# Transformer layer with windowed attention, gated recurrence, cross-attention and SiLU-gated feed-forward

A Trainium2 kernel in Tile, and a series of changes to it. Each change is traced through the code, then its result is given.

The kernel runs one transformer layer over 2048 tokens of width 1024: a mixing stage, cross-attention whose weights `fold_cross` combines in advance, and a gated feed-forward network. Operands of the large products are split into an F32R `hi` and a remainder `lo`, and three matmuls per pair add up in PSUM. `phases` works through jobs made of blocks: a block of kind "s" takes seven product steps and one of kind "p" takes four, while `half` loads resident operands into "row" tiles and queues their splits in `pending`, and `streamed` loads and splits the other operand. Tile hands out slots per tag and places all semaphores. `behind()` adds edges that put a split after the newest scalar and vector instructions recorded by `mark`.

## The inputs

The reference program's inputs, by name, type and shape:

~~~text
x: float32 [1, 2048, 1024]
mem: float32 [1, 256, 1024]
w_in: float32 [1, 1024, 2816]
sinks: float32 [1, 8]
hgrn_lb: float32 [2, 512]
hgrn_onorm: float32 [1, 128]
w_out: float32 [1, 1024, 1024]
g_mix_pre: float32 [1, 1024]
g_mix_post: float32 [1, 1024]
g_mem: float32 [1, 1024]
g_x_pre: float32 [1, 1024]
g_x_post: float32 [1, 1024]
wq_x: float32 [1, 1024, 1024]
wk_x: float32 [1, 1024, 1024]
wv_x: float32 [1, 1024, 1024]
wo_x: float32 [1, 1024, 1024]
g_ffn_pre: float32 [1, 1024]
g_ffn_post: float32 [1, 1024]
w_gate: float32 [1, 1024, 2816]
w_up: float32 [1, 1024, 2816]
w_down: float32 [1, 2816, 1024]
~~~

## The kernel

This version passes the check below. Parts that the changes do not touch are left out, as marked.

~~~python
import contextlib
import itertools
import numpy as np
import concourse.bacc as _bacc
import concourse.bass as bass
import concourse.tile as tile
from concourse import bass_utils, mybir
from concourse.masks import make_identity
F32 = mybir.dt.float32
F32R = mybir.dt.float32r
I32 = mybir.dt.int32
AF = mybir.ActivationFunctionType
ALU = mybir.AluOpType
AX = mybir.AxisListType
P = 128
T = 2048
D = 1024
M = 256
DIN = 2816
DFF = 2816
KT = D // P
NFF = DFF // P
NB = 2
TB = T // NB
NPB = TB // P
NT = T // P
EPS = 1e-6
BIG = 1e30
C_KA, C_VA, C_QH, C_FH, C_IH, C_GH = 512, 640, 768, 1280, 1792, 2304
def f32(ap):
    return ap.bitcast(F32)
def tc_pool(tc, name):
    return tc.tile_pool(name=name, bufs=2, space=bass.MemoryType.PSUM, reuse_waits="tile")
FOUR = {k: (k, 2) for k in "gtsh"}
MOST = dict(g=("m", 6), t=("m", 6), s=("s", 2), h=("s", 2))
class Layer:
    def __init__(self, tc, I, out):
        self.tc = tc
        self.nc = tc.nc
        self.I = I
        self.out = out
    def small(self, role, w=1):
        self._n += 1
        return self.sm.tile([P, w], F32, tag=role, name=f"{role}_{self._n}")
    def io_tile(self, tag):
        self._n += 1
        return self.io.tile([P, D], F32, tag=tag, name=f"{tag}_{self._n}", bufs=3 if tag == "x" else 2)
    def banks(self, at, name, **bufs):
        self.psum = at.enter_context(tc_pool(self.tc, name))
        self.kinds = bufs
    def bank(self, kind):
        self._n += 1
        tag, bufs = self.kinds[kind]
        return self.psum.tile([P, 512], F32, tag=tag, name=f"ps{tag}_{self._n}", bufs=bufs)
    def load(self, dst, src):
        self.nc.sync.dma_start(dst, src)
    def store(self, dst, src):
        self.nc.sync.dma_start(dst, src)
    def gain_tile(self):
        self._n += 1
        return self.gp.tile([P, D], F32, tag="g", name=f"g_{self._n}")
    def extra_tile(self):
        self._n += 1
        return self.st_pool.tile([P, D], F32, tag="extra", name=f"extra_{self._n}", bufs=1)
    def gain(self, ap):
        g = self.gain_tile()
        self.load(g, ap[0:1, :].broadcast_to([P, D]))
        return g
    def rstd(self, parts, n, role):
        nc = self.nc
        v = self.small(role + "_v")
        if len(parts) == 2:
            nc.gpsimd.tensor_scalar(v, parts[0], parts[1], 1.0 / n, ALU.add, ALU.mult)
            w = self.small(role + "_w")
            nc.gpsimd.tensor_scalar(w, v, EPS, None, ALU.add)
            v = w
        else:
            nc.gpsimd.tensor_scalar(v, parts[0], 1.0 / n, EPS, ALU.mult, ALU.add)
        r = self.small(role + "_r")
        nc.gpsimd.tensor_tensor(r, v, self.mhalf[:, 0:1], ALU.pow)
        return r
    def pre_norm(self, h, g, in_place=False):
        nc = self.nc
        u = self.io_tile("u")
# ... lines 85 to 91 left out
    def transpose_split(self, u, hi_of, lo_of, kinds="sh"):
        nc = self.nc
        for q in range(2):
# ... lines 95 to 99 left out
            nc.scalar.activation(hi_of(q), pv, AF.Copy)
            nc.vector.tensor_tensor(lo_of(q), pv, f32(hi_of(q)), ALU.subtract)
    def raw_tile(self):
        self._n += 1
        return self.wp.tile([P, D], F32, tag="raw", name=f"raw_{self._n}", bufs=3)
    def split_tiles(self):
        self._n += 1
        hi = self.wp.tile([P, D], F32R, tag="hi", name=f"whi_{self._n}", bufs=2)
        lo = self.wp.tile([P, D], F32R, tag="lo", name=f"wlo_{self._n}", bufs=2)
        return hi, lo
    def split(self, raw, hi, lo, engine="P"):
        self.split2(raw, hi, lo, engine)
    def wcols(self, w, c0, engine="P"):
        raw = self.raw_tile()
        self.load(raw.rearrange("p (k c) -> p k c", k=KT), w[:, c0:c0 + P].rearrange("(k p) c -> p k c", p=P))
        hi, lo = self.split_tiles()
        self.split(raw, hi, lo, engine)
        return (hi.rearrange("p (k c) -> p k c", k=KT), lo.rearrange("p (k c) -> p k c", k=KT))
    def mm3(self, ps, pairs):
        nc = self.nc
        n = len(pairs)
        for i, ((ah, al), (bh, bl)) in enumerate(pairs):
            nc.tensor.matmul(ps, ah, bh, start=(i == 0), stop=False)
            nc.tensor.matmul(ps, ah, bl, start=False, stop=False)
            nc.tensor.matmul(ps, al, bh, start=False, stop=(i == n - 1))
    def run(self):
        tc, nc, I = self.tc, self.nc, self.I
# ... lines 127 to 140 left out
        with (
            tc.tile_pool(name="cst", bufs=1) as self.cst,
            tc.tile_pool(name="sm", bufs=3, **kw) as self.sm,
            tc.tile_pool(name="edge", bufs=1, side="right") as edge,
        ):
            self.consts()
            for pool in (self.cst, edge):
                nc.gpsimd.memset(pool.tile([P, 24], F32, name="pad"), 0.0)
            with (
                tc.tile_pool(name="gp", bufs=1, **kw) as self.gp,
                tc.tile_pool(name="big", bufs=4, **kw) as self.big,
            ):
                self.mix()
    def mix(self):
        tc, I = self.tc, self.I
        kw = dict(reuse_waits="tile")
        with contextlib.ExitStack() as left:
            def pool(name, at, **k):
                return at.enter_context(tc.tile_pool(name=name, bufs=1, **k, **kw))
            self.mc = pool("mc", left)
            self.r_x = self.cst.tile([P, NT], F32, name="r_x")
            with (
                tc.tile_pool(name="t1", bufs=3, **kw) as self.ts,
                tc.tile_pool(name="t2", bufs=3, **kw) as self.tb,
                tc.tile_pool(name="s1", bufs=2, side="right", **kw) as self.st_pool,
# ... lines 166 to 174 left out
            with tc.tile_pool(name="sw", bufs=1, side="right", **kw) as self.sw:
# ... lines 176 to 192 left out
            with tc.tile_pool(name="xp", bufs=1, side="right", **kw) as self.xp:
# ... lines 194 to 197 left out
                for _ in range(8):
                    next(phases)
                for _ in fold:
                    pass
            left.close()
            with (
                tc.tile_pool(name="t3", bufs=3, **kw) as self.ts,
                tc.tile_pool(name="t4", bufs=3, **kw) as self.tb,
                tc.tile_pool(name="s3", bufs=2, side="right", **kw) as self.st_pool,
# ... lines 207 to 212 left out
    def consts(self):
        nc = self.nc
        self.ident = self.cst.tile([P, P], F32, name="ident")
        make_identity(nc, self.ident)
        self.mhalf = self.cst.tile([P, 8], F32, name="mhalf")
        nc.vector.memset(self.mhalf, -0.5)
    def fold_cross(self):
        nc, ph = self.nc, self.xp
        gx = ph.tile([P, KT], F32, name="gx")
        self.load(gx, self.I["g_x_pre"].rearrange("r (k p) -> p (r k)", p=P))
        nc.vector.tensor_scalar_mul(gx, gx, float(M) ** -0.5)
        g = self.gain(self.I["g_mem"])
        mT = [ph.tile([P, KT, M], F32R, name=f"mT{i}") for i in range(2)]
        raw_tile, split_tiles = self.raw_tile, self.split_tiles
        def projected(w):
            dst = [ph.tile([P, KT, M], F32R, tag=f"kv{i}", name=f"kv{i}_{self._n}") for i in range(2)]
            for j in range(KT):
                wh, wl = self.wcols(w, j * P, "A")
                ps = self.bank("sh"[j % 2])[:, :M]
                self.mm3(ps, [((wh[:, k, :], wl[:, k, :]), (mT[0][:, k, :], mT[1][:, k, :])) for k in range(KT)])
                nc.scalar.activation(dst[0][:, j, :], ps, AF.Copy)
                nc.vector.tensor_tensor(dst[1][:, j, :], ps, f32(dst[0][:, j, :]), ALU.subtract)
                yield dst
        for t in range(M // P):
            m = raw_tile()
            self.load(m, self.I["mem"][t * P:(t + 1) * P, :])
            u = self.pre_norm(m, g)
            self.transpose_split(u, lambda q: mT[0][:, 4 * q:4 * q + 4, t * P:(t + 1) * P],
                                 lambda q: mT[1][:, 4 * q:4 * q + 4, t * P:(t + 1) * P])
        for kT in projected(self.I["wk_x"]):
            yield
        for d in range(KT):
# ... lines 245 to 248 left out
            tl = tl.rearrange("p (k c) -> p k c", k=KT)
            self.transpose_split(wq, lambda q: th[:, 4 * q:4 * q + 4, :], lambda q: tl[:, 4 * q:4 * q + 4, :])
            o = self.io_tile("x")
            for q in range(2):
# ... lines 253 to 263 left out
        for h in range(4):
            banks = [[self.bank(k) for k in "sh"] for _ in range(2)]
            for i in range(2):
                j = 2 * h + i
                raw = raw_tile()
                self.load(raw, self.I["wo_x"][j * P:(j + 1) * P, :])
                wh, wl = split_tiles()
                self.split(raw, wh, wl, "A")
                for mt in range(2):
                    ms = slice(mt * P, (mt + 1) * P)
                    ah, al = vT[0][:, j, ms], vT[1][:, j, ms]
                    for q in range(2):
                        sl = slice(q * 512, (q + 1) * 512)
                        nc.tensor.matmul(banks[mt][q], ah, wh[:, sl], start=(i == 0), stop=False)
                        nc.tensor.matmul(banks[mt][q], ah, wl[:, sl], start=False, stop=False)
                        nc.tensor.matmul(banks[mt][q], al, wh[:, sl], start=False, stop=(i == 1))
                if i == 0:
                    yield
# ... lines 282 to 287 left out
    def mix_consts(self):
        nc, ph = self.nc, self.mc
        I = self.I
        lb = ph.tile([P, 2, 4], F32, name="lb")
        self.load(lb, I["hgrn_lb"].rearrange("r (h p) -> p r h", p=P))
        d = self.small("mc", 4)
        nc.gpsimd.tensor_tensor(d, lb[:, 0, :], lb[:, 1, :], ALU.subtract)
        t = self.small("mc", 4)
        nc.scalar.activation(t, d, AF.Tanh, scale=0.5)
        self.fa = ph.tile([P, 4], F32, name="fa")
        self.fb = ph.tile([P, 4], F32, name="fb")
        nc.vector.tensor_scalar(self.fa, t, 0.25, 0.75, ALU.mult, ALU.add)
        nc.vector.tensor_scalar(self.fb, t, -0.25, 0.25, ALU.mult, ALU.add)
        self.sink = ph.tile([P, 8], F32, name="sink")
        self.load(self.sink, I["sinks"][0:1, :].broadcast_to([P, 8]))
        self.nsink = ph.tile([P, 8], F32, name="nsink")
        nc.vector.tensor_scalar_mul(self.nsink, self.sink, -1.0)
        on = ph.tile([P, 1], F32, name="on_raw")
        self.load(on, I["hgrn_onorm"].rearrange("r p -> p r"))
        self.onorm = ph.tile([P, 1], F32, name="onorm")
        nc.vector.tensor_scalar_mul(self.onorm, on, 0.5)
        self.reset = ph.tile([P, 8, 64], F32, name="reset")
        nc.vector.memset(self.reset, 1.0)
        nc.vector.memset(self.reset[:, :, 0:1], 0.0)
        self.dl = ph.tile([P, 4, T // 64 + 1], F32, name="dl")
        nc.vector.memset(self.dl[:, :, 0:1], 0.0)
        self.G = ph.tile([P, NT, 4, 2], F32, name="G")
        self.G1 = ph.tile([P, NT, 4], F32, name="G1")
    def zero_tiles(self):
        nc, ph = self.nc, self.hg
        self.wmask = self.sw.tile([P, M], F32, name="wmask")
# ... lines 319 to 321 left out
        cm = self.io.tile([P, P], F32, tag="u", name="cm", bufs=2)
# ... lines 323 to 325 left out
        self.cmask = ph.tile([P, P], I32, name="cmask")
        nc.vector.tensor_copy(self.cmask, cm)
        self.atz = []
        for i in range(2):
            a = ph.tile([P, 4, P], F32, name=f"atz{i}")
# ... lines 331 to 333 left out
        self.W = ph.tile([P, 4, P], F32, tag="W", name="W0", bufs=3)
        nc.gpsimd.memset(self.W, 0.0)
    ORDER = [(4, 5), (0, 1), (2, 3)] + [(10 + h, 6 + h) for h in range(4)] + [(c, c + 1) for c in range(14, 22, 2)]
    def pair_tile(self):
        self._n += 1
        return self.st_pool.tile([P, 2, D], F32, tag="pair", name=f"pair_{self._n}", bufs=5)
# ... lines 340 to 345 left out
    def in_first(self):
        nc, I = self.nc, self.I
        stage = []
        def x_loads(s, tiles):
            if tiles[0] == 0:
                stage.append(self.tb.tile([P, 4, D], F32, tag="T", name=f"x0_{s}", bufs=3))
# ... lines 352 to 356 left out
        junk = self.tb.tile([P, 4, D], F32, tag="T", name="x0_j", bufs=3)
# ... lines 358 to 370 left out
        def copied(s, i, banks):
            for q in range(2):
                nc.scalar.activation(raw[q, s][:, :, i * P:(i + 1) * P], banks[q], AF.Copy)
        def parts(s, i, q):
            o = slice(i * P, (i + 1) * P)
            return T[key[q, s]][:, 0, :, o], T[key[q, s]][:, 1, :, o]
# ... lines 377 to 383 left out
        def later(i):
            banks = flipped(1, i, "sh")
            copied(1, i, banks)
            for q in range(2):
                self.split2(raw[q, 1][:, :, i * P:(i + 1) * P], *parts(1, i, q), "P")
# ... lines 389 to 392 left out
        for q in range(2):
            for s in range(2):
                T[key[q, s]] = self.big.tile([P, 2, 4, 512], F32R, tag="big", name=f"u0_{q}{s}")
        second = {}
        def fetch():
            for s in range(2):
                for q in range(2):
                    r = self.pair_tile().rearrange("p a d -> p (a d)").rearrange("p (k t) -> p k t", k=4)
                    self.load(r, self.un_d[4 * q:4 * q + 4, :, s * 512:(s + 1) * 512].rearrange("k p t -> p k t"))
                    second[q, s] = r
                    yield
# ... lines 404 to 429 left out
        for s in range(2):
            u.append([])
            for q in range(2):
                self._n += 1
                t = self.big.tile([P, 2, 4, 512], F32R, tag="big", name=f"u1_{q}{s}")
# ... lines 435 to 439 left out
    def in_block(self, ca, cb, beside, get, between):
        nc, w = self.nc, self.I["w_in"]
        z, x = [], []
        def load(t, j):
            if between and j:
                between()
            for i, c in enumerate((ca, cb)):
                self.load(t[:, :, i * P:(i + 1) * P], w[j * 512:(j + 1) * 512, c * P:(c + 1) * P]
                          .rearrange("(k p) c -> p k c", p=P))
        def stream(kind):
            for n in beside:
                t = self.pair_tile()
# ... lines 452 to 456 left out
        def out(i, j, a, b):
# ... lines 458 to 471 left out
            else:
                self._n += 1
                t = self.st_pool.tile([P, 512], F32, tag="part", name=f"th_{self._n}", bufs=3)
                nc.scalar.activation(t, a, AF.Tanh, scale=0.5)
                nc.vector.scalar_tensor_tensor(zs, t, 1.0, a, ALU.add, ALU.mult)
        def after():
            for n, p in x:
                self.normed(p[:, 0, :], p[:, 1, :])
            c0 = ca * P
            if C_FH <= c0 < C_IH:
                e = self.pair_tile()
                self.decays(0, (c0 - C_FH) // P, z[0][:, 0, :], e[:, 0, :], e[:, 1, :])
                yield
                yield
                for j in range(2):
                    sl = slice(j * 512, (j + 1) * 512)
                    nc.vector.scalar_tensor_tensor(z[0][:, 1, sl], z[0][:, 1, sl], -0.5 * float(P) ** -0.5,
                                                   e[:, 0, sl], ALU.mult, ALU.mult)
            for i, c in enumerate((ca, cb)):
                self.store(self.z_d[c * P:(c + 1) * P, 0:TB], z[0][:, i, :])
            for _ in range(3 if C_FH <= c0 < C_IH else 4):
                yield
            for n, p in x:
                self.store_transposed(self.un_d, n, self.transposed(p[:, 0, :], p[:, 1, :]))
                yield
# ... lines 497 to 535 left out
    def decays(self, b, h, f, e1, e2):
        nc = self.nc
        NCB = TB // 64
# ... lines 539 to 558 left out
    def swa_front(self, n, kinds):
# ... lines 560 to 565 left out
        for g in range(2):
            qd = ph.tile([P, 4, P], F32, tag="qd", name=f"qd{n}_{g}")
# ... lines 568 to 570 left out
            q = ph.tile([P, 4, P], F32R, tag="qs", name=f"qs{n}_{g}", bufs=2)
# ... lines 572 to 574 left out
        kr = ph.tile([P, 2, M], F32, tag="kr", name=f"kr{n}")
        kl = ph.tile([P, 2, M], F32R, tag="kl", name=f"kl{n}")
        kh = ph.tile([P, 2, M], F32R, tag="kh", name=f"kh{n}")
# ... lines 578 to 582 left out
        vr = ph.tile([P, P], F32, tag="vr", name=f"vr{n}")
# ... lines 584 to 586 left out
        vst = ph.tile([P, 2, P], F32R, tag="vst", name=f"vst{n}", bufs=3)
# ... lines 588 to 593 left out
        S = []
        for g in range(2):
            mn = self.small("w_mn", 4)
            den = self.small("w_den", 4)
            for i2 in range(2):
                s = ph.tile([P, 2, M], F32, tag="S", name=f"S{n}_{g}{i2}", bufs=6)
# ... lines 600 to 625 left out
    def swa_back(self, n, kinds, S, vs):
# ... lines 627 to 630 left out
        ys = ph.tile([P, 4, P], F32, tag="ys", name=f"ys{n}")
        for g in range(2):
            t = []
            for kb in range(nk):
# ... lines 635 to 638 left out
                th = ph.tile([P, 512], F32R, tag="pth", name=f"pth{n}_{g}{kb}", bufs=3)
                tl = ph.tile([P, 512], F32R, tag="ptl", name=f"ptl{n}_{g}{kb}", bufs=2)
# ... lines 641 to 652 left out
    def hgrn_front(self, n, kinds):
# ... lines 654 to 656 left out
        kinds = itertools.cycle(kinds)
        def get(t, c):
            self.load(t, z[c:c + 512, t0:t0 + P].rearrange("(h p) t -> p h t", p=P))
            return t
        def new(tag, bufs=1, w=P):
            return ph.tile([P, 4, w], F32, tag=tag, name=f"{tag}{n}", bufs=bufs)
        def c8(ap):
            return ap.rearrange("p h (c t) -> p (h c) t", t=64)
        k1 = get(new("k1"), C_FH)
# ... lines 666 to 694 left out
    def hgrn_state(self, n, kinds, kt, vt):
        nc, ph = self.nc, self.hg
        prev = self.W
        W = self.W = ph.tile([P, 4, P], F32, tag="W", name=f"W{n}", bufs=3)
# ... lines 699 to 704 left out
    def hgrn_out(self, n, kinds, q6, at, vt, W):
        nc, ph = self.nc, self.hg
        sg = ph.tile([P, 4, P], F32, tag="sg", name=f"sg{n}")
# ... lines 708 to 714 left out
        on = ph.tile([P, 4, P], F32, tag="on", name=f"on{n}")
# ... lines 716 to 732 left out
    def hgrn(self, pairs, kinds):
        f, o = {}, {}
        for n in itertools.chain(pairs, (None, None)):
            if f:
                m, (q6, at, kt, vt) = f.popitem()
                W = self.hgrn_state(m, kinds, kt, vt)
# ... lines 739 to 756 left out
    STEPS = {"s": (1, 5, 6, 3, 7, 2, 4), "p": (1, 2, 8, 3), "q": (1, 2, 8, 3)}
    TAKES = {"s": (1,) * 7, "p": (2, 2, 0, 0), "q": (4, 0, 0, 0)}
    BLOCK = {1: (0, 0), 8: (0, 1), 2: (1, 0), 3: (1, 1)}
    def split2(self, raw, hi, lo, engine):
        if engine == "A":
            self.nc.scalar.activation(hi, raw, AF.Copy)
        else:
            self.nc.gpsimd.tensor_scalar(hi, raw, 1.0, 1.0, ALU.mult, ALU.mult)
        self.nc.vector.tensor_tensor(lo, raw, f32(hi), ALU.subtract)
    CHAIN = (5, 7, 6, 4)
    def resident(self, get, nk, key, dst, keep, sums):
        nc = self.nc
        halves = [(0, (nk + 1) // 2), ((nk + 1) // 2, nk)]
        def fetched(a, b):
            if key in self.BLOCK:
                return get(*self.BLOCK[key], a, b - a), None
            if sums:
                return get(key, None, a, b - a), None
            if key == 5:
                return get(0, 1, a, b - a), get(0, 0, a, b - a)
            if key == 7:
                return get(1, 1, a, b - a), get(0, 1, a, b - a)
            if key == 6:
                return keep[7][len(src)], get(0, 0, a, b - a)
            return get(1, 0, a, b - a), keep[6][len(src)]
        def split(a, b, t, o):
            if o is not None:
                nc.vector.tensor_tensor(t, t, o, ALU.add if key == 6 else ALU.subtract)
            self.split2(t, dst[:, 0, a:b], dst[:, 1, a:b], "A")
        src = []
        for a, b in halves:
            t, o = fetched(a, b)
            src.append(t)
            if key in (6, 7):
                keep[key] = src
            yield lambda a=a, b=b, t=t, o=o: split(a, b, t, o)
    def combined(self, get, nk, dst):
        nc = self.nc
        halves = [(0, (nk + 1) // 2), ((nk + 1) // 2, nk)]
        for a, b in halves:
            def put(key, t, o, op):
                with self.behind():
                    nc.vector.tensor_tensor(t, t, o, op)
                self.store(dst[self.CHAIN.index(key), :, a * 512:b * 512], t.rearrange("p k d -> p (k d)"))
            for x, y in (((1, 1, 7), (0, 1, 0)), (None, (0, 0, 6)), (None, (1, 0, 4)), ((0, 1, 5), (0, 0, 0))):
                if x:
                    key, op, t = x[2], ALU.subtract, get(0, *x[:2], a, b - a)
                o = get(1, *y[:2], a, b - a)
                for _ in range(4):
                    yield
                if y[2] == 6:
                    put(6, t, o, ALU.add)
                elif y[2] == 4:
                    put(4, o, t, ALU.subtract)
                else:
                    put(key, t, o, ALU.subtract)
                yield
    @contextlib.contextmanager
    def behind(self):
        with contextlib.ExitStack() as at:
            for e in (mybir.EngineType.Activation, mybir.EngineType.DVE):
                if self.last.get(e) is not None:
                    at.enter_context(self.tc.issue_after(self.last[e]))
            yield
    def mark(self):
        traced = self.nc.cur_bb.bb.instructions
        self.last = {}
        for e in (mybir.EngineType.Activation, mybir.EngineType.DVE):
            self.last[e] = next((i for i in reversed(traced) if i.engine == e), None)
    def streamed(self, load, nk, kind, engine=None):
        nc = self.nc
        raw = []
        for j in range(2):
            self._n += 1
            t = self.ts.tile([P, 4, 256], F32, tag="raw", name=f"sraw_{self._n}", bufs=self.raws)[:, :nk, :]
            load(t, j)
            raw.append(t)
        yield None
        a11, a21 = raw[0][:, :, 0:P], raw[0][:, :, P:2 * P]
        a12, a22 = raw[1][:, :, 0:P], raw[1][:, :, P:2 * P]
        def made(src, e):
            self._n += 1
            t = self.ts.tile([P, 2, 4, P], F32R, tag="S", name=f"S_{self._n}", bufs=5)[:, :, :nk, :]
            self.split2(src, t[:, 0], t[:, 1], engine or e)
            return t
        def combine(a, b, op):
            self._n += 1
            t = self.st_pool.tile([P, 4, P], F32, tag="sum", name=f"sum_{self._n}", bufs=3)[:, :nk, :]
            nc.vector.tensor_tensor(t, a, b, op)
            return t
        if kind in "pq":
            for a, e in ((a11, "P"), (a21, "A"), (a12, "P"), (a22, "P")):
                yield made(a, e)
            return
        yield made(a11, "A")
        s1 = combine(a21, a22, ALU.add)
        yield made(s1, "P")
        s2 = combine(s1, a11, ALU.subtract)
        yield made(s2, "A")
        yield made(combine(a12, s2, ALU.subtract), "A")
        yield made(combine(a11, a21, ALU.subtract), "P")
        yield made(a12, "A")
        yield made(a22, "P")
# ... lines 860 to 870 left out
    def seven(self, S, T, nk, out, addend):
# ... lines 872 to 875 left out
        def copy(ps, i, j):
            self._n += 1
            t = self.st_pool.tile([P, 512], F32, tag="part", name=f"part_{self._n}", bufs=3)
# ... lines 879 to 883 left out
        for p in self.STEPS["s"]:
# ... lines 885 to 905 left out
            yield
    def eight(self, S, T, nk, out, addend, halves=False):
        a11, a21 = S[:2]
        x, y = self.bank("g"), self.bank("t")
# ... lines 910 to 941 left out
    def phases(self, jobs, first, prologue=None):
        steps = [(n, i, p) for n, job in enumerate(jobs) for i, b in enumerate(job[2])
                 for p in self.STEPS[b[0]]]
        takes = [c for job in jobs for b in job[2] for c in self.TAKES[b[0]]]
        need = list(itertools.accumulate(takes)) + [sum(takes)] * 2
        uses = {}
        for g, (n, i, p) in enumerate(steps):
            key = (n, p, i > len(jobs[n][2]) // 2 if p == 8 else 0)
            uses.setdefault(key, []).append(g)
        queue = sorted(uses, key=lambda k: (uses[k][0] - (5 if k[1] == 7 and jobs[k[0]][3] is None else 0), k))
        slots = [("A", -2, i) for i in range(4)] + [("B", -1, i) for i in range(3)]
        T, keep = {}, [{} for _ in jobs]
        current, left = [None], {}
        pending = []
        if first:
            for i, p in enumerate(first):
                k = (0, p, False)
                queue.remove(k)
                T[k] = first[p]
                left[k] = 0
                slots[i] = ("A", uses[k][-1], i)
        def fetch(n, tile):
            def get(i, j, a, c):
                t = tile().rearrange("p (k d) -> p k d", d=512)[:, :c]
                if j is None:
                    self.load(t.rearrange("p k d -> p (k d)"), jobs[n][3][self.CHAIN.index(i), :, a * 512:(a + c) * 512])
                else:
                    jobs[n][0](t, i, j, a, c)
                return t
            return jobs[n][0] if first else get
        def lag(k):
            return 2 if k[1] in self.BLOCK or jobs[k[0]][3] is not None else 0
        def split(g):
            if pending and pending[0][0] <= g:
                _, k, f = pending.pop(0)
                f()
                left[k] -= 1
                return True
            return False
        def half(g, tile):
            if current[0] is None:
                if not queue:
                    return False
                free = min(slots, key=lambda s: s[1])
                if free[1] > g:
                    return False
                n, p, _ = k = queue.pop(0)
                slots.remove(free)
                slots.append((free[0], uses[k][-1], free[2]))
                self._n += 1
                dst = (self.big if free[0] == "A" else self.tb).tile(
                    [P, 2, 4, 512], F32R, tag="big" if free[0] == "A" else "T", name=f"T_{self._n}",
                    bufs=4 if free[0] == "A" else 3)[:, :, :jobs[n][1]]
                T[k] = dst
                left[k] = 2
                current[:] = [(k, self.resident(fetch(n, tile), jobs[n][1], p, dst, keep[n], jobs[n][3] is not None)), 0]
            k, f = current[0]
            pending.append((g + lag(k), k, next(f)))
            current[1] += 1
            if current[1] == 2:
                next(f, None)
                current[0] = None
            return True
        class Ready(dict):
            def __getitem__(_, p):
                q = next(q for q in range(g, len(steps)) if steps[q][2] == p)
                n, i, _ = steps[q]
                key = (n, p, i > len(jobs[n][2]) // 2 if p == 8 else 0)
                while left.get(key, 1):
                    if not split(len(steps)):
                        assert half(g - 1, self.row_tile), (g, key, queue[:3], slots)
                return T[key]
        blocks = [b for job in jobs for b in job[2]]
        streams, ready, made = [], [], [0]
        def stream(at):
            if at < len(blocks):
                streams.append(blocks[at][1](blocks[at][0]))
                next(streams[-1])
        def upto(count):
            while made[0] < count:
                s = next(streams[0], None)
                if s is None:
                    streams.pop(0)
                    continue
                ready.append(s)
                made[0] += 1
        if not first:
            for i in range(8):
                half(-1, prologue)
                split(len(steps))
                yield
        stream(0)
# ... lines 1034 to 1041 left out
        for _, nk, bl, _, beside in jobs:
            for i, (kind, _, out, follow, addend) in enumerate(bl):
                stream(at + 1)
                after += [f() for f in beside.get(i, ())]
                run = (self.seven(ready, Ready(), nk, out, addend) if kind == "s" else
                       self.eight(ready, Ready(), nk, out, addend, kind == "q"))
                for q in range(len(self.STEPS[kind])):
                    next(run)
                    self.mark()
                    upto(need[g + 2])
                    for _ in range(1 if kind == "s" else 2):
                        for f in list(after):
                            if next(f, after) is after:
                                after.remove(f)
                        if pending and lag(pending[0][1]):
                            with self.behind():
                                split(g)
                        else:
                            split(g)
                        half(g, self.row_tile)
                    g += 1
                after.append(follow())
                at += 1
        for f in after:
# ... lines 1066 to 1077 left out
    def store_transposed(self, dst, n, tv):
        self.store(dst[:, :, n * P:(n + 1) * P].rearrange("k p t -> p k t"), tv)
    def jobs(self):
        I = self.I
        def w_out(t, i, j, k0, n):
            if i:
                weights(I["w_out"], 0, 4)(t, i, j, k0, n)
                return
            for s in range(2):
                r = 256 * s + 64 * k0
                self.load(t[64 * s:64 * s + 64], I["w_out"][r:r + 64 * n, j * 512:(j + 1) * 512]
                          .rearrange("(k p) d -> p k d", p=64))
        def weights(src, r0, nk):
            return lambda t, i, j, k0, n: self.load(
                t, src[r0 + (i * nk + k0) * P:r0 + (i * nk + k0 + n) * P, j * 512:(j + 1) * 512]
                .rearrange("(k p) d -> p k d", p=P))
        def ffn_u(b):
            return lambda t, i, j, k0, n: self.load(
                t, self.u_d[4 * i + k0:4 * i + k0 + n, :, b * TB + j * 512:b * TB + (j + 1) * 512]
                .rearrange("k p t -> p k t"))
        def kinds(blocks, n=0):
            return [("p" if i < n or i == len(blocks) - 1 else "s",) + b for i, b in enumerate(blocks)]
        def sums(name, src, nk):
            dst = self.tc.dram_tile([4, P, nk * 512], F32, name=name)
            def get(which, i, j, k0, n):
                t = (self.gain_tile, self.extra_tile)[which]().rearrange("p (k d) -> p k d", d=512)[:, :n]
                src(t, i, j, k0, n)
                return t
            return dst, lambda: self.combined(get, nk, dst)
        def in_turn(*what):
            return lambda: itertools.chain.from_iterable(w() for w in what)
        qk, vo = weights(self.qk_d, 0, 4), weights(self.vo_d, 0, 4)
        down = [(weights(I["w_down"], f0 * P, nk), f0, nk) for f0, nk in ((0, 3), (6, 4), (14, 4))]
        vo_s, u_s = sums("vo_s", vo, 4), sums("u_s", ffn_u(1), 4)
        d_s = [sums(f"d_s{c}", src, nk) for c, (src, _, nk) in enumerate(down)]
        jobs = [(w_out, 4, kinds([self.mixed_block(n) for n in range(0, NT, 2)], 2), None, {}),
                (qk, 4, kinds([self.score_block(n) for n in range(0, NT, 2)], 1), None, {1: [vo_s[1]]}),
                (vo, 4, kinds([self.value_block(n) for n in range(0, NT, 2)]), vo_s[0], {})]
        for b in range(NB):
            beside = {2: [in_turn(*(d[1] for d in d_s))]} if b else {4: [u_s[1]]}
            jobs.append((ffn_u(b), 4, kinds([blk for f in range(0, NFF, 2) for blk in self.hidden_blocks(b, f)], 1 - b),
                         u_s[0] if b else None, beside))
        for c, (src, f0, nk) in enumerate(down):
            jobs.append((src, nk, kinds([self.down_block(c, f0, nk, n) for n in range(0, NT, 2)]), d_s[c][0], {}))
        k, s, o, f, a = jobs[-1][2][-1]
        jobs[-1][2][-1] = ("s", s, o, f, a)
        return jobs
    def row_tile(self):
        self._n += 1
        return self.st_pool.tile([P, D], F32, tag="row", name=f"row_{self._n}", bufs=9)
    def rows_of(self, src, n):
        t = self.row_tile()
        self.load(t, src[n * P:(n + 1) * P, :])
        return t
    def tokens(self, src, n):
        return lambda kind: self.streamed(lambda t, j: self.load(
            t, src[4 * j:4 * j + 4, :, n * P:(n + 2) * P].rearrange("k p t -> p k t")), 4, kind)
    def mean_square(self, a, to):
        self._n += 1
        junk = self.st_pool.tile([P, 512], F32, tag="part", name=f"junk_{self._n}", bufs=3)
        self.nc.scalar.activation(junk, a, AF.Square, scale=float(D) ** -0.5, accum_out=to)
    def mean_squares(self, y, i, ss):
        for q in range(2):
            self.mean_square(y[:, q * 512:(q + 1) * 512], ss[:, 2 * i + q:2 * i + q + 1])
# ... lines 1142 to 1151 left out
    def squared(self, d, a, b, to):
        nc = self.nc
        if b is not None:
            nc.vector.tensor_tensor(d, a, b, ALU.add)
        else:
            nc.scalar.activation(d, a, AF.Copy)
        self.mean_square(d, to)
    def add(self, d, src, n):
        self.nc.gpsimd.dma_start(d, src[n * P:(n + 1) * P, :], accum_op=ALU.add)
    def mixed_block(self, n):
        nc = self.nc
        y, ss = {}, []
        def out(i, j, a, b):
            if not y:
                ss.append(self.small("q_s", 4))
                if not n:
                    self.g_mix_post = self.gain(self.I["g_mix_post"])
            if i not in y:
                y[i] = self.row_tile()
            self.squared(y[i][:, j * 512:(j + 1) * 512], a, b, ss[0][:, 2 * i + j:2 * i + j + 1])
        def after():
            r = self.rstds(ss[0])
            s2 = self.small("q_s", 4)
            for i in range(2):
                nc.vector.scalar_tensor_tensor(y[i], y[i], r[:, i:i + 1], self.g_mix_post, ALU.mult, ALU.mult)
                self.add(y[i], self.I["x"], n + i)
                self.store(self.h1_d[(n + i) * P:(n + i + 1) * P, :], y[i])
                yield
            yield
            for i in range(2):
                self.mean_squares(y[i], i, s2)
                yield
            r = self.rstds(s2)
            nc.gpsimd.tensor_scalar(self.r_x[:, n:n + 2], r, 1.0, None, ALU.mult)
            for i in range(2):
                self.store_transposed(self.h1t_d, n + i, self.transposed(y[i], self.row_tile()))
                yield
        return self.tokens(self.y_d, n), out, after, None
    def score_block(self, n):
        nc = self.nc
        p, den = {}, {}
        def out(i, j, a, b):
            if i not in p:
                p[i] = self.row_tile()
                den[i] = self.small("x_den", 4)
            d = p[i][:, j * 512:(j + 1) * 512]
            if b is not None:
                nc.vector.tensor_tensor(d, a, b, ALU.add)
                a = d
            r = self.r_x[:, n + i:n + i + 1]
            mx = self.small("x_mx", 2)
            nc.vector.tensor_reduce(mx, a.rearrange("p (h m) -> p h m", h=2), AX.X, ALU.max, negate=True)
            mr = self.small("x_mr", 2)
            nc.gpsimd.tensor_scalar(mr, mx, r, None, ALU.mult)
            for h in range(2):
                nc.scalar.activation(d[:, h * M:(h + 1) * M], a[:, h * M:(h + 1) * M], AF.Exp, bias=mr[:, h:h + 1],
                                     scale=r, accum_out=den[i][:, 2 * j + h:2 * j + h + 1])
        def after():
            for i in range(2):
                rd = self.small("mc", 4)
                nc.vector.reciprocal(rd, den[i])
                for h in range(4):
                    nc.vector.tensor_scalar_mul(p[i][:, h * M:(h + 1) * M], p[i][:, h * M:(h + 1) * M], rd[:, h:h + 1])
                yield
            yield
            yield
            for i in range(2):
                self.store_transposed(self.pt_d, n + i, self.transposed(p[i], p[i]))
                yield
        return self.tokens(self.h1t_d, n), out, after, None
    def value_block(self, n):
        nc = self.nc
        y, ss = {}, []
        def out(i, j, a, b):
            if not y:
                ss.append(self.small("q_s", 4))
            if i not in y:
                y[i] = self.row_tile()
                if n == 0 and len(y) == 1:
                    self.g_x_post = self.gain(self.I["g_x_post"])
                    self.g_ffn_pre = self.extra_tile()
                    self.load(self.g_ffn_pre, self.I["g_ffn_pre"][0:1, :].broadcast_to([P, D]))
            self.squared(y[i][:, j * 512:(j + 1) * 512], a, b, ss[0][:, 2 * i + j:2 * i + j + 1])
        def after():
            r = self.rstds(ss[0])
            s2 = self.small("q_s", 4)
            for i in range(2):
                nc.vector.scalar_tensor_tensor(y[i], y[i], r[:, i:i + 1], self.g_x_post, ALU.mult, ALU.mult)
                self.add(y[i], self.h1_d, n + i)
                self.store(self.h2_d[(n + i) * P:(n + i + 1) * P, :], y[i])
                yield
            yield
            for i in range(2):
                self.mean_squares(y[i], i, s2)
                yield
            r = self.rstds(s2)
            u = [self.row_tile() for _ in range(2)]
            for i in range(2):
                nc.vector.scalar_tensor_tensor(u[i], y[i], r[:, i:i + 1], self.g_ffn_pre, ALU.mult, ALU.mult)
                yield
            yield
            for i in range(2):
                self.store_transposed(self.u_d, n + i, self.transposed(u[i], u[i]))
                yield
        return self.tokens(self.pt_d, n), out, after, None
    def hidden_blocks(self, b, f):
        nc = self.nc
        act = {}
        def stream(w):
            return lambda kind: self.streamed(lambda t, j: self.load(
                t, w[j * 512:(j + 1) * 512, f * P:(f + 2) * P].rearrange("(k p) c -> p k c", p=P)), 4, kind, "A")
        def gate(i, j, a, c):
            if i not in act:
                act[i] = self.row_tile()
            d = act[i][:, j * 512:(j + 1) * 512]
            if c is not None:
                nc.vector.tensor_tensor(d, a, c, ALU.add)
                a = d
            nc.scalar.activation(d, a, AF.Silu)
        done = []
        def up(i, j, a, c):
            d = act[i][:, j * 512:(j + 1) * 512]
            if c is not None:
                nc.vector.tensor_tensor(c, a, c, ALU.add)
                a = c
            nc.vector.tensor_tensor(d, a, d, ALU.mult)
            done.append((i, j))
            if (i, 1 - j) in done:
                self.store(self.h_d[f + i, :, b * TB:(b + 1) * TB], act[i])
        def nothing():
            return iter(())
        return [(stream(self.I["w_gate"]), gate, nothing, None), (stream(self.I["w_up"]), up, nothing, None)]
    def down_block(self, c, f0, nk, n):
# ... lines 1285 to 1288 left out
        y, x, ss = {}, {}, []
        def stream(kind):
            if late:
                for i in range(2):
# ... lines 1293 to 1298 left out
        def part(i, j):
            return y[i][:, j * 512:(j + 1) * 512]
# ... lines 1301 to 1330 left out
        def after():
            if end:
                return
            s2 = self.small("q_s", 4) if last else None
            for i in range(0 if late else 2):
                if c:
                    self.add(y[i], self.y2_d, n + i)
                if not last:
                    self.store(self.y2_d[(n + i) * P:(n + i + 1) * P, :], y[i])
                yield
            if last:
                if not late:
                    yield
                for i in range(2):
                    self.mean_squares(y[i], i, s2)
                yield
                r = self.rstds(s2)
                for i in range(2):
                    nc.vector.scalar_tensor_tensor(y[i], y[i], r[:, i:i + 1], self.g_post, ALU.mult, ALU.mult)
                    self.add(y[i], self.h2_d, n + i)
                    self.store(self.out[(n + i) * P:(n + i + 1) * P, :], y[i])
                    yield
        return stream, out, after, part if late else None
NAMES = ("x", "mem", "w_in", "sinks", "hgrn_lb", "hgrn_onorm", "w_out", "g_mix_pre", "g_mix_post", "g_mem",
         "g_x_pre", "g_x_post", "wq_x", "wk_x", "wv_x", "wo_x", "g_ffn_pre", "g_ffn_post", "w_gate", "w_up",
         "w_down")
FLAT = ("x", "mem", "w_in", "w_out", "wq_x", "wk_x", "wv_x", "wo_x", "w_gate", "w_up", "w_down")
def kernel(**inputs):
# ... lines 1359 to 1363 left out
    I = {k: nc.dram_tensor(f"in_{k}_dram", v.shape, mybir.dt.from_np(v.dtype), kind="ExternalInput").ap()
         for k, v in host.items()}
    out = nc.dram_tensor("out_0_dram", (T, D), F32, kind="ExternalOutput").ap()
# ... lines 1367 to 1371 left out
~~~

## The check

Each version is built for the chip and then run in the instruction-level simulator with its race detector on. The run must end, and the outputs must be finite and agree with the reference within bounds. A version can fail by a data race (a PSUM bank conflict among them), a semaphore race, a deadlock, NaN or inf, wrong values, a read of memory that it has not written, or a refusal by the build. The simulator fills memory that was never written with NaN and refuses most reads of bytes that still belong to an earlier tile. Tile gives a tile its slot at its first write; tiles of one tag take their slots in the order in which the code first writes them, while other ready work may be reordered; a deadlock over slots is found when the kernel is built.

## Change 1, to the kernel above

~~~diff
--- before.py
+++ after.py
@@ -101,19 +101,21 @@
             nc.vector.tensor_tensor(lo_of(q), pv, f32(hi_of(q)), ALU.subtract)
     def raw_tile(self):
         self._n += 1
-        return self.wp.tile([P, D], F32, tag="raw", name=f"raw_{self._n}", bufs=3)
+        return self.wp.tile([P, D], F32, tag="raw", name=f"raw_{self._n}", bufs=2)
     def split_tiles(self):
         self._n += 1
         hi = self.wp.tile([P, D], F32R, tag="hi", name=f"whi_{self._n}", bufs=2)
         lo = self.wp.tile([P, D], F32R, tag="lo", name=f"wlo_{self._n}", bufs=2)
         return hi, lo
-    def split(self, raw, hi, lo, engine="P"):
-        self.split2(raw, hi, lo, engine)
-    def wcols(self, w, c0, engine="P"):
+    def split(self, raw, hi, lo, lo_engine=None):
+        nc = self.nc
+        nc.gpsimd.tensor_scalar(hi, raw, 1.0, 1.0, ALU.mult, ALU.mult)
+        (lo_engine or nc.vector).tensor_tensor(lo, raw, f32(hi), ALU.subtract)
+    def wcols(self, w, c0, lo_engine=None):
         raw = self.raw_tile()
         self.load(raw.rearrange("p (k c) -> p k c", k=KT), w[:, c0:c0 + P].rearrange("(k p) c -> p k c", p=P))
         hi, lo = self.split_tiles()
-        self.split(raw, hi, lo, engine)
+        self.split(raw, hi, lo, lo_engine)
         return (hi.rearrange("p (k c) -> p k c", k=KT), lo.rearrange("p (k c) -> p k c", k=KT))
     def mm3(self, ps, pairs):
         nc = self.nc
@@ -227,7 +229,7 @@
         def projected(w):
             dst = [ph.tile([P, KT, M], F32R, tag=f"kv{i}", name=f"kv{i}_{self._n}") for i in range(2)]
             for j in range(KT):
-                wh, wl = self.wcols(w, j * P, "A")
+                wh, wl = self.wcols(w, j * P)
                 ps = self.bank("sh"[j % 2])[:, :M]
                 self.mm3(ps, [((wh[:, k, :], wl[:, k, :]), (mT[0][:, k, :], mT[1][:, k, :])) for k in range(KT)])
                 nc.scalar.activation(dst[0][:, j, :], ps, AF.Copy)
@@ -268,7 +270,7 @@
                 raw = raw_tile()
                 self.load(raw, self.I["wo_x"][j * P:(j + 1) * P, :])
                 wh, wl = split_tiles()
-                self.split(raw, wh, wl, "A")
+                self.split(raw, wh, wl)
                 for mt in range(2):
                     ms = slice(mt * P, (mt + 1) * P)
                     ah, al = vT[0][:, j, ms], vT[1][:, j, ms]
~~~

The change gives the tag "raw" two slots instead of three, and makes `split` write `hi` on the GpSimd engine and `lo` on the vector engine unless `lo_engine` is given. Two things are to be checked: whether each "raw" tile's readers can finish before the second tile after it is first written, and whether every caller of `split` and `wcols` passes arguments that fit the new signature.

`wcols` takes one "raw" tile, loads it and calls `split`, which reads it twice: `nc.gpsimd.tensor_scalar(hi, raw, 1.0, 1.0, ALU.mult, ALU.mult)` and the subtract into `lo`. Both reads are traced before `wcols` returns, so before the load into the next "raw" tile. The `wo_x` loop loads and splits its tile inside one iteration too, and the `mem` loop hands `m` to `pre_norm` before it takes another. In `projected` and the `wo_x` loop the two `hi` and two `lo` slots are freed by matmuls of the iteration that filled them. No printed reader of a tile needs a later tile, so the load into the second tile after it waits only for work traced earlier, and two slots close no circle.

The printed callers are `self.wcols(w, j * P)` and `self.split(raw, wh, wl)`; neither passes a letter, so `lo_engine` is None and `(lo_engine or nc.vector)` gives the vector engine. `resident` and `streamed` call `split2`, whose signature with an engine letter is untouched. The `split` inside `phases` and the one inside `resident` are local functions.

Verdict: it passes the check.

Result: the version passed the check.

## Change 2, to the kernel above

~~~diff
--- before.py
+++ after.py
@@ -101,7 +101,7 @@
             nc.vector.tensor_tensor(lo_of(q), pv, f32(hi_of(q)), ALU.subtract)
     def raw_tile(self):
         self._n += 1
-        return self.wp.tile([P, D], F32, tag="raw", name=f"raw_{self._n}", bufs=3)
+        return self.wp.tile([P, D], F32, tag="raw", name=f"raw_{self._n}", bufs=2)
     def split_tiles(self):
         self._n += 1
         hi = self.wp.tile([P, D], F32R, tag="hi", name=f"whi_{self._n}", bufs=2)
@@ -227,7 +227,7 @@
         def projected(w):
             dst = [ph.tile([P, KT, M], F32R, tag=f"kv{i}", name=f"kv{i}_{self._n}") for i in range(2)]
             for j in range(KT):
-                wh, wl = self.wcols(w, j * P, "A")
+                wh, wl = self.wcols(w, j * P)
                 ps = self.bank("sh"[j % 2])[:, :M]
                 self.mm3(ps, [((wh[:, k, :], wl[:, k, :]), (mT[0][:, k, :], mT[1][:, k, :])) for k in range(KT)])
                 nc.scalar.activation(dst[0][:, j, :], ps, AF.Copy)
~~~

The change cuts the tag "raw" from three slots to two and lets `projected` call `wcols` with its default engine "P", while the `wo_x` split stays on "A". Two things are to be checked: whether `hi` from `nc.gpsimd.tensor_scalar` and the `lo` subtracted from it still sum to `raw`, and whether loads into two "raw" slots never wait on work that is itself waiting for those loads.

With "P", `split2` writes `hi` by `tensor_scalar` with two multiplications by 1.0, and `nc.vector.tensor_tensor(lo, raw, f32(hi), ALU.subtract)` then reads back the `hi` that was stored. Whatever the F32R write rounds away is therefore in `lo`, up to the rounding of `lo` itself, and Tile orders the subtract after the write. The GpSimd engine has no PSUM access, as the Trainium skill's page "PSUM — Partial Sum Buffer" states; here `raw` is filled by a DMA and `hi` feeds a matmul as an operand, so both lie in SBUF. `streamed` already splits with "P" by the same instruction.

A "raw" tile in `projected` has three accesses: its load, the `hi` multiplication and the `lo` subtract, all traced before `mm3` of that `j` and before the next load. The `wo_x` loop also traces load and split of one tile before it takes another. With two slots, a load waits for the two reads of the tile two places earlier. Those reads wait for their own load and for `hi` and `lo` slots that earlier matmuls release. Every wait points to work traced earlier, so no circle exists.

Verdict: it passes the check.

Result: the version passed the check.

## Change 3, on top of change 1

~~~diff
--- before.py
+++ after.py
@@ -998,7 +998,7 @@
                 left[k] = 2
                 current[:] = [(k, self.resident(fetch(n, tile), jobs[n][1], p, dst, keep[n], jobs[n][3] is not None)), 0]
             k, f = current[0]
-            pending.append((g + lag(k), k, next(f)))
+            pending.append((g + 2, k, next(f)))
             current[1] += 1
             if current[1] == 2:
                 next(f, None)
~~~

The change makes `half` queue every pending split two steps later, where some keys had no lag before. Two things are to be checked: whether the nine "row" slots can hold the fetched tiles until their deferred splits without a circular wait, and whether `Ready` has each `T[key]` fully split, in the order the `keep` tiles need, before a product reads it, the last steps included.

In a job without sums, keys 5 and 7 take two "row" tiles per half. In job 0 the prologue serves keys 1, 2, 8 and 3 from another tile function, so the first "row" fetches are key 7 in step 0 and key 5 in step 1. With the two `y` rows of the first block that makes 4 + 2 + 4 = 10 tiles for nine slots. The tenth load waits for an `o` of key 7, which only the subtract of its split reads. `lag` still gives 0 for a chain key of a job without sums, so that split is traced outside `behind()`. It needs its loads and a destination whose former products are traced, since `half` requires `free[1] <= g`. That holds in every job without sums, so no circle forms.

`Ready` calls `split(len(steps))` until `left` is zero. An entry queued by step g - 1 is due at g + 1, and g is at most `len(steps) - 1`, so it always qualifies, in the last step too. `pending` is popped in order, and `queue` sorts key 7, moved five steps forward, before 6 and 4. The in-place add into the `keep` tiles therefore follows key 7's split.

Verdict: it passes the check.

Result: the version passed the check.

## Change 4, on top of change 1

~~~diff
--- before.py
+++ after.py
@@ -1055,10 +1055,7 @@
                         for f in list(after):
                             if next(f, after) is after:
                                 after.remove(f)
-                        if pending and lag(pending[0][1]):
-                            with self.behind():
-                                split(g)
-                        else:
+                        with self.behind():
                             split(g)
                         half(g, self.row_tile)
                     g += 1
~~~

The change runs every `split(g)` of the main step loop in `phases` inside `self.behind()`, whatever the key's lag. Two things are to be checked: whether no instruction held in `self.last` waits, through a tile slot or a PSUM bank, on a split ordered behind it, and whether splits without lag still give `T[key]` its data before the matmuls that read it without closing a cycle.

The first gate block of `ffn_u(0)` is of kind "p" by `kinds(..., 1 - b)`. While it runs, the nine "row" slots hold `y[0]` and `y[1]` of `value_block(14)`, the two tiles in `keep[7]`, two `t` of key 5, two `o` of key 6, and `act[0]`. The `y` rows are released by the writes of `u[i]`, "row" tiles first written after `act[1]`. The `keep` tiles last until key 4, and `act[0]` until `up`.

The `AF.Silu` activation that first writes `act[1]` therefore needs a tenth slot. `mark` records it as the newest scalar instruction, and `behind()` places key 5's split after it. The `hi` copy of that split waits for the Silu, the Silu waits for a slot, and the `t` slots wait for that copy. Key 6's adds stand behind the newest vector instruction, key 5's `lo` subtract, which reads the same `hi`.

At the second place `Ready` still traces each split before its products. But the matmuls that read `T[key]` for key 5 never start, so "S", "sum" and streamed "raw" slots fill up as well, and the build stops on the circle.

Verdict: it deadlocks.

Result: the version deadlocked.

~~~text
DeadlockException: Deadlock detected!
Tile sraw_2217_13682 (needed by I-13683, InstDMACopy from kernel.py::56) is waiting for a slot of tag 'raw' of pool 't3' (bufs=4); all of that tag's slots are held by sraw_2160_13312, sraw_2193_13519, sraw_2194_13521, sraw_2216_13680.
Tile row_2175_13416 (needed by I-13417, InstActivation from kernel.py::1269) is waiting for a slot of tag 'row' of pool 's3' (bufs=9); all of that tag's slots are held by row_2123_13158, row_2125_13174, row_2141_13241, row_2148_13256, row_2155_13300, row_2157_13306, row_2170_13367, row_2173_13388, row_2174_13402.
Tile sum_2227_13738 (needed by I-13739, InstTensorTensor from kernel.py::847) is waiting for a slot of tag 'sum' of pool 's3' (bufs=3); all of that tag's slots are held by sum_2214_13675, sum_2220_13699, sum_2224_13719.
[cut]
~~~

## Change 5, on top of change 3

~~~diff
--- before.py
+++ after.py
@@ -56,14 +56,9 @@
         self.nc.sync.dma_start(dst, src)
     def store(self, dst, src):
         self.nc.sync.dma_start(dst, src)
-    def gain_tile(self):
+    def gain(self, ap):
         self._n += 1
-        return self.gp.tile([P, D], F32, tag="g", name=f"g_{self._n}")
-    def extra_tile(self):
-        self._n += 1
-        return self.st_pool.tile([P, D], F32, tag="extra", name=f"extra_{self._n}", bufs=1)
-    def gain(self, ap):
-        g = self.gain_tile()
+        g = self.gp.tile([P, D], F32, tag="g", name=f"g_{self._n}")
         self.load(g, ap[0:1, :].broadcast_to([P, D]))
         return g
     def rstd(self, parts, n, role):
@@ -800,19 +795,17 @@
                 with self.behind():
                     nc.vector.tensor_tensor(t, t, o, op)
                 self.store(dst[self.CHAIN.index(key), :, a * 512:b * 512], t.rearrange("p k d -> p (k d)"))
-            for x, y in (((1, 1, 7), (0, 1, 0)), (None, (0, 0, 6)), (None, (1, 0, 4)), ((0, 1, 5), (0, 0, 0))):
-                if x:
-                    key, op, t = x[2], ALU.subtract, get(0, *x[:2], a, b - a)
-                o = get(1, *y[:2], a, b - a)
-                for _ in range(4):
-                    yield
-                if y[2] == 6:
-                    put(6, t, o, ALU.add)
-                elif y[2] == 4:
-                    put(4, o, t, ALU.subtract)
-                else:
-                    put(key, t, o, ALU.subtract)
-                yield
+            b11, b12, b22, b21 = [get(i, j, a, b - a) for i, j in ((0, 0), (0, 1), (1, 1), (1, 0))]
+            for _ in range(4):
+                yield
+            put(7, b22, b12, ALU.subtract)
+            yield
+            put(5, b12, b11, ALU.subtract)
+            yield
+            put(6, b11, b22, ALU.add)
+            yield
+            put(4, b21, b11, ALU.subtract)
+            yield
     @contextlib.contextmanager
     def behind(self):
         with contextlib.ExitStack() as at:
@@ -971,8 +964,6 @@
                     jobs[n][0](t, i, j, a, c)
                 return t
             return jobs[n][0] if first else get
-        def lag(k):
-            return 2 if k[1] in self.BLOCK or jobs[k[0]][3] is not None else 0
         def split(g):
             if pending and pending[0][0] <= g:
                 _, k, f = pending.pop(0)
@@ -1055,10 +1046,7 @@
                         for f in list(after):
                             if next(f, after) is after:
                                 after.remove(f)
-                        if pending and lag(pending[0][1]):
-                            with self.behind():
-                                split(g)
-                        else:
+                        with self.behind():
                             split(g)
                         half(g, self.row_tile)
                     g += 1
@@ -1101,22 +1089,20 @@
             return [("p" if i < n or i == len(blocks) - 1 else "s",) + b for i, b in enumerate(blocks)]
         def sums(name, src, nk):
             dst = self.tc.dram_tile([4, P, nk * 512], F32, name=name)
-            def get(which, i, j, k0, n):
-                t = (self.gain_tile, self.extra_tile)[which]().rearrange("p (k d) -> p k d", d=512)[:, :n]
+            def get(i, j, k0, n):
+                t = self.row_tile().rearrange("p (k d) -> p k d", d=512)[:, :n]
                 src(t, i, j, k0, n)
                 return t
             return dst, lambda: self.combined(get, nk, dst)
-        def in_turn(*what):
-            return lambda: itertools.chain.from_iterable(w() for w in what)
         qk, vo = weights(self.qk_d, 0, 4), weights(self.vo_d, 0, 4)
         down = [(weights(I["w_down"], f0 * P, nk), f0, nk) for f0, nk in ((0, 3), (6, 4), (14, 4))]
-        vo_s, u_s = sums("vo_s", vo, 4), sums("u_s", ffn_u(1), 4)
+        qk_s, vo_s, u_s = sums("qk_s", qk, 4), sums("vo_s", vo, 4), sums("u_s", ffn_u(1), 4)
         d_s = [sums(f"d_s{c}", src, nk) for c, (src, _, nk) in enumerate(down)]
-        jobs = [(w_out, 4, kinds([self.mixed_block(n) for n in range(0, NT, 2)], 2), None, {}),
-                (qk, 4, kinds([self.score_block(n) for n in range(0, NT, 2)], 1), None, {1: [vo_s[1]]}),
+        jobs = [(w_out, 4, kinds([self.mixed_block(n) for n in range(0, NT, 2)], 2), None, {3: [qk_s[1]]}),
+                (qk, 4, kinds([self.score_block(n) for n in range(0, NT, 2)]), qk_s[0], {2: [vo_s[1]]}),
                 (vo, 4, kinds([self.value_block(n) for n in range(0, NT, 2)]), vo_s[0], {})]
         for b in range(NB):
-            beside = {2: [in_turn(*(d[1] for d in d_s))]} if b else {4: [u_s[1]]}
+            beside = {3: [d_s[0][1]], 8: [d_s[1][1]], 13: [d_s[2][1]]} if b else {4: [u_s[1]]}
             jobs.append((ffn_u(b), 4, kinds([blk for f in range(0, NFF, 2) for blk in self.hidden_blocks(b, f)], 1 - b),
                          u_s[0] if b else None, beside))
         for c, (src, f0, nk) in enumerate(down):
@@ -1231,7 +1217,7 @@
                 y[i] = self.row_tile()
                 if n == 0 and len(y) == 1:
                     self.g_x_post = self.gain(self.I["g_x_post"])
-                    self.g_ffn_pre = self.extra_tile()
+                    self.g_ffn_pre = self.st_pool.tile([P, D], F32, name="g_ffn_pre", bufs=1)
                     self.load(self.g_ffn_pre, self.I["g_ffn_pre"][0:1, :].broadcast_to([P, D]))
             self.squared(y[i][:, j * 512:(j + 1) * 512], a, b, ss[0][:, 2 * i + j:2 * i + j + 1])
         def after():
~~~

The change loads all four blocks of each half in `combined` into "row" tiles, adds `qk_s`, reschedules the `beside` work, and puts every step-loop split behind `self.last`. Two things are to be checked: whether every `put` store into `qk_s`, `vo_s`, `u_s` and `d_s` is traced before `resident` loads it, and whether nine "row" slots serve all their holders without a circular wait.

`combined` yields 4 + 4 times per half, 16 times in all, and a step of an "s" block advances it once, so one run covers 7 + 7 + 2 steps. `qk_s` starts at block 3 of job 0 and ends in block 5; the loads of job 1 begin in block 6, once slots fall free. `vo_s` starts at block 2 of 8. `u_s` starts at block 4, and `d_s` at blocks 3, 8 and 13, of 22. Every `put` is traced before its load.

The circle is over "row" slots. In the first gate block of `ffn_u(0)`, a "p" block, the nine slots hold `y[0]` and `y[1]` of `value_block(14)`, two `keep[7]` tiles, two `t` of key 5, two `o` of key 6, and `act[0]`. The `y` rows need `u[i]`, which comes after `act[1]` in the tag.

The `AF.Silu` that first writes `act[1]` waits for a slot. Key 5's split, now inside `behind()`, stands after that activation, and the `t` rows cannot go before its `hi` copy. Key 6's adds stand behind key 5's `lo` subtract, which needs that `hi`. Nothing moves, and the build reports a deadlock.

Verdict: it deadlocks.

Result: the version deadlocked.

~~~text
DeadlockException: Deadlock detected!
Tile sraw_2222_13695 (needed by I-13696, InstDMACopy from kernel.py::56) is waiting for a slot of tag 'raw' of pool 't3' (bufs=4); all of that tag's slots are held by sraw_2165_13325, sraw_2198_13526, sraw_2199_13528, sraw_2221_13693.
Tile row_2180_13429 (needed by I-13430, InstActivation from kernel.py::1258) is waiting for a slot of tag 'row' of pool 's3' (bufs=9); all of that tag's slots are held by row_2128_13171, row_2130_13187, row_2146_13254, row_2153_13269, row_2160_13313, row_2162_13319, row_2175_13380, row_2178_13401, row_2179_13415.
Tile sum_2232_13751 (needed by I-13752, InstTensorTensor from kernel.py::840) is waiting for a slot of tag 'sum' of pool 's3' (bufs=3); all of that tag's slots are held by sum_2219_13688, sum_2225_13712, sum_2229_13732.
[cut]
~~~
